# A change to a kernel

A Trainium2 kernel in raw Bass. Each change is traced through the code before it is run; then its result is given, and at the end why.

## The inputs

From the reference program:

~~~python
D_MODEL = 1024
BATCH = 1
SEQ = 256
DEPTH = 1
GDN_HEADS = 8
GDN_DK = 128
GDN_DV = 128
GDN_CONV = 4
GDN_CHUNK = 64
DIL_PATTERN = ((128, 1), (512, 4), (2048, 16))
DIL_HEADS_PER_GROUP = 4
DIL_HD = 128
DIL_BLOCK = 128
N_EXPERTS = 64
TOP_K = 8
N_GROUPS = 8
TOPK_GROUPS = 4
D_EXPERT = 256
D_SHARED = 256
ROUTE_SCALE = 2.5
MOE_TOKEN_BLOCK = 512
EPS = 1e-6
GDN_QK_W = GDN_HEADS * GDN_DK
GDN_V_W = GDN_HEADS * GDN_DV
N_DIL_GROUPS = len(DIL_PATTERN)
DIL_HEADS = N_DIL_GROUPS * DIL_HEADS_PER_GROUP
DIL_W = DIL_HEADS * DIL_HD
DIL_OUT_W = DIL_HEADS_PER_GROUP * DIL_HD
SPLIT_WIDTHS = (GDN_QK_W, GDN_QK_W, GDN_V_W, GDN_V_W, GDN_HEADS, GDN_HEADS,
                DIL_W, DIL_W, DIL_W, D_MODEL, D_MODEL)
IN_W = sum(SPLIT_WIDTHS)
SPLIT_OFFSETS = tuple(sum(SPLIT_WIDTHS[:i + 1]) for i in range(len(SPLIT_WIDTHS) - 1))
DEPTH_2 = 2
N_MIXERS = 2
N_META = 16
N_HEADS = 8
HEAD_DIM = D_MODEL // (2 * N_HEADS)
V_DIM = 2 * HEAD_DIM
CONV_WIDTH = 3
CONV_GROUPS = 8
def setup_inputs(seed=0):
    out = dict(first_inputs(seed))
    for name, value in second_inputs(seed + 1).items():
        if name != "x":
            out[name + "_2"] = value
    return out
def setup_inputs(seed=0):
    import zlib
    import numpy as np
    out = dict(_drawn_inputs(seed))
    spreads = {}
    factors = {'dil_q_norm_g': 3.562, 'dil_k_norm_g': 3.084}
    for name, (base, spread) in spreads.items():
        noise = np.random.default_rng([zlib.crc32(name.encode()), seed]).standard_normal(out[name].shape)
        drawn = base * np.exp(spread * noise) if base else spread * noise
        out[name] = __import__('jax').numpy.asarray(drawn.astype(out[name].dtype))
    for name, factor in factors.items():
        out[name] = (out[name] * factor).astype(out[name].dtype)
    return out
~~~

## The kernel

This version passes the check below. Parts that the changes do not touch are left out, as marked.

~~~python
from contextlib import ExitStack
import concourse.bass as bass
import numpy as np
from concourse import mybir
ALU = mybir.AluOpType
ACT = mybir.ActivationFunctionType
AX = mybir.AxisListType
F32 = mybir.dt.float32
F32R = mybir.dt.float32r
P = 128
D = 1024
KB = 8
T = 256
# ... lines 14 to 19 left out
NE = 64
# ... lines 21 to 27 left out
NDENSE = 12
LANES = 4
CAP = P // LANES
NQUAD = (NE - NDENSE) // LANES
NROW = NE - NDENSE
LAST = NQUAD - 1
# ... lines 34 to 45 left out
    at, out = 0, {}
# ... lines 47 to 121 left out
    at, before, count, held, touched, dense = {}, {}, [0] * RAW, [None] * RAW, list(range(-RAW, 0)), ("w_eg", "w_eu", "w_ed")
# ... lines 123 to 130 left out
        elif key not in EARLY:
# ... lines 132 to 152 left out
USED = used_counts()
# ... lines 154 to 157 left out
    at, out = {"A": 0, "D": 0, "P": 0}, {}
# ... lines 159 to 164 left out
HI = {"mix": 0, "ffn": 1, "att": 2, "mlp0": 3, "conv": 4, "mlp1": 5}
LOWS = ["DDDDDDDD"] * 6
def low_counts():
    at, out = {"D": 0, "P": 0}, {}
# ... lines 169 to 181 left out
    at, out = {"evA": 0, "evD": 0}, {}
# ... lines 183 to 191 left out
def weave(mains, side, num, den, head=0):
# ... lines 193 to 213 left out
def event_tables():
    lists = {
# ... lines 216 to 221 left out
        "nrm_act": [x for p in range(4) for x in (f"sq{p}0", f"sq{p}1", f"std{p}")],
        "nrm_dve": [("qn", p, j) for p in range(4) for j in range(2)],
        "dil_pe": [("sum", i) for i in range(12)],
# ... lines 225 to 252 stand in the diff
    }
    for d in range(2):
        lists[f"delta{d}_pe"] = [(x, r) for r in range(2) for x in
                                 ["kk", "gb", "qk", "atb", ("tb", 0), ("tb", 1)]
# ... lines 257 to 265 left out
        lists[f"delta{d}_pool"] = [(x, r) for r in range(2) for x in
                                   ["A0", "M0", ("UO", 2), ("qd", 0), ("qd", 1)] + [("UO", s) for s in LV[1:]]
                                   + [("yl", 0), ("yl", 1)]]
        lists[f"da{d}_pe"] = [(x, r) for r in range(2) for i in range(2) for x in
                              [("sc", i)] + [("tr", i, j) for j in range(i + 1)] + [("pv", i)]]
        lists[f"da{d}_act"] = [(x, r) for r in range(2) for i in range(2) for x in
                               [("ex", i)] + [("pt", i, j) for j in range(i + 1)] + [("yh", i)]]
        lists[f"da{d}_dve"] = [(x, r) for r in range(2) for i in range(2) for x in
                               [("ms", i, j) for j in range(i + 1)] + [("nm", i), ("pw", i), ("yl", i)]]
# ... lines 275 to 287 left out
    lists.update(att_pe=pe, att_act=act, att_dve=dve, att_pool=pool)
# ... lines 289 to 299 left out
    at, out = {"act": 0, "dve": 0}, {}
# ... lines 301 to 307 left out
        self.e, self.S, self.own, self.n, self.seen, self.made = e, S, own, 0, {}, {}
    def wait_ge(self, name, value):
        if name in EVT:
            value = EVT[name][value]
        if self.seen.get(name, 0) < value:
            self.e.wait_ge(self.S[name], value)
            self.seen[name] = value
    def then_inc(self, ins, name, event=None):
        self.made[name] = self.made.get(name, 0) + 1
        if event is not None:
            want = EVT[name][event] if name in EVT else event
            assert want == self.made[name], (name, event, want, self.made[name])
        ins.then_inc(self.S[name], 1)
    def chain(self, ins):
        ins.then_inc(self.S[self.own], 1)
        self.n += 1
# ... lines 324 to 326 left out
def program(nc, ins, out):
# ... lines 328 to 330 left out
    with ctx:
        def sb(name, cols, dt=F32, scope=ctx):
            return scope.enter_context(nc.sbuf_tensor(name, [P, cols], dt))[:, :]
        def sbr(name, cols, scope=ctx):
            return sb(name + "_h", cols, F32R, scope), sb(name + "_l", cols, F32R, scope)
        S = {}
# ... lines 337 to 346 left out
        ps = [ctx.enter_context(nc.psum_tensor(f"ps{i}", [P, 512], F32))[:, :] for i in range(8)]
# ... lines 348 to 362 left out
        SV = [sb(f"sms{i}", 8) for i in range(12)]
# ... lines 364 to 377 left out
        ident, ones, eps = cn("ident"), cn("ones"), cn("eps")
        sd, sg = ExitStack(), ExitStack()
# ... lines 380 to 419 left out
        mk = rt[:, 384:512].rearrange("p (t e) -> p t e", t=2)
# ... lines 421 to 428 left out
        mks = sb("mks", 2 * NROW, scope=sr).rearrange("p (t e) -> p t e", t=2)
# ... lines 430 to 436 left out
        num = sb("num", 64, mybir.dt.int32, sx)
        src = sb("src", 3 * NQUAD, mybir.dt.int32, sx)
        cms = sb("cms", 128, scope=sx).rearrange("p (t e) -> p t e", t=2)
# ... lines 440 to 446 left out
        DG = sb("dg", T, scope=sx).rearrange("p (t n) -> p t n", t=2)
        SEL = sb("sel", 512, F32R, sx).rearrange("p (t n) -> p t n", t=2)
        ST = [sb(f"selt{i}", 256, F32R, sx) for i in range(2)]
        HG = scr[:, 0:2048].rearrange("p (k n) -> p k n", k=KB)
        AP, CWB = scr[:, 2048:2304], scr[:, 2304:2560]
# ... lines 452 to 464 left out
        PP = [sb(f"pp{i}", 832, scope=sa).rearrange("p (c k) -> p c k", c=2) for i in range(2)]
# ... lines 466 to 509 left out
        LAYER = [(XL, LATE), (X0, T)]
        SCOL = {"x": X0, "r1": X0, "d1": X0}
        SBANK = {"x": 7, "r1": 2, "r2": 3, "m0": 4, "a0": 5, "d0": 4, "b0": 5, "m1": 4, "a1": 5, "d1": 4}
# ... lines 513 to 518 stand in the diff
        def half_raw(u):
            key = SPLIT[u // 2]
            slot, landed = PLACE[key]
# ... lines 522 to 530 left out
        def finished(i):
            q, n = divmod(i, 3)
            return (("gt", q, 1), ("up", q, 1), ("dn", q, 1, 1))[n]
# ... lines 534 to 541 left out
        def sync_engine(e):
            w = Eng(e, S, "act")
            def of_place(name, p):
                w.wait_ge("rt_dve", "num")
                return ins[name][e.value_load(num[0:1, p:p + 1], min_val=0, max_val=NE - 1)]
            def free_ring(key):
                if key[0] == "piece":
                    w.wait_ge("quad_pe", finished(key[1]))
# ... lines 550 to 555 left out
            def load_paired(key):
                i, j = divmod(PAIRED[key], LANES)
                w.wait_ge("rt_pe", "cs")
# ... lines 559 to 561 left out
                if i >= 2:
                    w.wait_ge("quad_pe", finished(i - 2))
                e.dma_start(BUF[i % 2][:, j * 2048:(j + 1) * 2048], of_place("w" + key[0][1:], key[1])).then_inc(S[f"lane{i % 2}"], 16)
            def load(m):
# ... lines 566 to 576 left out
                if name in ("w_eg", "w_eu", "w_ed"):
                    src = ins[{"w_eg": "w_sg", "w_eu": "w_su", "w_ed": "w_sd"}[name]] if n == NE else of_place(name, n)
                else:
                    src = ins[name][n]
# ... lines 581 to 613 left out
        def tensor_engine(e):
            w = Eng(e, S, "act")
            def mm(o, a, b, start=True, stop=True, skip=False):
                return e.matmul(o, a, b, start=start, stop=stop, skip_group_check=skip)
# ... lines 618 to 622 left out
            def tr(o, a, n=P):
# ... lines 624 to 626 left out
            def proj(u, o, inst, k0, k1, c=X0):
                for k in range(k0, k1):
                    w.wait_ge("wl", u + 1)
                    w.wait_ge(*HLV[inst, k])
                    ins_ = mm3(o, blk(u, k), hx(k, c), k == 0, k == KB - 1)
                return ins_
# ... lines 633 to 734 left out
            def spread(p, j):
                bk = ps[4 if j and p < 2 else 2]
                w.wait_ge("nrm_act", f"std{p}")
                if j and p >= 2:
                    w.wait_ge("nrm_dve", ("qn", p, 0))
                for c in range(4):
                    t = mm(bk[:, c * P:(c + 1) * P], SV[0][:, 4 * j + c:4 * j + c + 1].to_broadcast([P, P]), ident)
                w.then_inc(t, "nrm_pe", ("spr", p, j))
# ... lines 743 to 1017 left out
            def logits(k):
                w.wait_ge("low", 2)
                w.wait_ge(*HLV[HI["ffn"], k])
                t = mm3(ps[3][0:64, 0:T], tuple(x[:, 64 * k:64 * k + 64] for x in wr_), hx(k), k == 0, k == KB - 1)
                if k == KB - 1:
                    w.then_inc(t, "rt_pe", "lg")
            def by_token(n):
                i, part, half = n // 4, n // 2 % 2, n % 2
                if n >= 4:
                    w.wait_ge("rt_act", ("ht", n - 4))
                for j in range(4):
                    t = tr(ps[4 + n % 4][:, j * P:(j + 1) * P], f32(H[part][:, 4 * half + j, META + i * P:META + (i + 1) * P]))
                w.then_inc(t, "rt_pe", ("ht", n))
            def count_tokens():
                w.wait_ge("rt_dve", "sel")
# ... lines 1033 to 1036 left out
                w.then_inc(t, "rt_pe", "cnt")
            def number_experts():
                w.wait_ge("rt_dve", "perm")
                w.then_inc(mm(ps[1][0:1, 128:192], ck("num", 64), perm), "rt_pe", "num")
                for i in range(2):
                    t = tr(ps[3][0:64, 256 + i * P:256 + (i + 1) * P], cmb[:, i, :])
                w.then_inc(t, "rt_pe", "cT")
            def sort_weights():
                w.wait_ge("rt_dve", "num")
                w.wait_ge("rt_act", "cT")
                for i in range(2):
                    t = mm(ps[1][:, 192 + 64 * i:256 + 64 * i], CT[0:64, i * P:(i + 1) * P], perm)
                w.then_inc(t, "rt_pe", "cs")
            def rank_tokens():
                w.wait_ge("rt_dve", "mk")
                n = NROW
                mm(ps[3][:, 0:n], cn("tri"), mks[:, 0, :])
                mm(ps[3][:, n:2 * n], ones, mks[:, 0, :], True, False)
                mm(ps[3][:, n:2 * n], cn("tri"), mks[:, 1, :], False, True)
                mm(ps[3][:, 2 * n:3 * n], ones, mks[:, 0, :], True, False)
                w.then_inc(mm(ps[3][:, 2 * n:3 * n], ones, mks[:, 1, :], False, True), "rt_pe", "rk")
            def moe():
                def down(i, m):
                    h = HALF["w_ed", DENSE[i]]
                    w.wait_ge("wl", h + m + 1)
                    w.wait_ge("moe_pool", ("al", i))
                    if i == 0:
                        w.wait_ge("rt_act", ("ht", 7))
                    for b in range(4):
                        k = 4 * m + b
                        for f in range(2):
                            x = mm3(region(k), blk(h + m, b, P, 512 * f), tuple(a[:, f * T:(f + 1) * T] for a in AR),
                                    i == 0 and k % 2 == 0 and f == 0, False, True)
                    w.then_inc(x, "used", USED[h + m])
                def gate(i, f, k0=0, k1=8):
                    g = HALF["w_eg", DENSE[i]]
                    if i:
                        w.wait_ge("moe_act", ("si", i - 1))
                    if i >= 2:
                        w.wait_ge("quad_act", ("gp", i - 1, 2))
# ... lines 1077 to 1088 stand in the diff
                        w.wait_ge("quad_act", ("gp", q, n - 2))
                    elif q and n:
# ... lines 1091 to 1096 stand in the diff
                            for a in HT:
                                c = i * 1024 + k * P
# ... lines 1099 to 1115 stand in the diff
                    if n == 0:
                        if q:
                            w.wait_ge("quad_dve", ("yl", q - 1, 1, r))
                        w.wait_ge("quad_act", ("gp", q, 3))
                    else:
                        w.wait_ge("quad_act", ("si", q, r))
                    sem, landed, x = piece(q, n)
                    if r:
                        w.wait_ge("quad_act", ("cp", q, n))
                        w.wait_ge("quad_dve", ("cp", q, n))
# ... lines 1126 to 1132 left out
                    w.then_inc(t, "quad_pe", (("gt", "up")[n], q, r))
                def turn(q, r):
                    w.wait_ge("quad_dve", ("a", q, r))
                    for f in range(2):
                        t = tr(ps[1 + 2 * r][:, f * P:(f + 1) * P], AP[:, f * P:(f + 1) * P])
                    w.then_inc(t, "quad_pe", ("at", q, r))
                def down_lanes(q, r, m):
                    sem, landed, x = piece(q, 2)
                    if r:
                        w.wait_ge("quad_dve", ("yl", q, 0, m))
                        w.wait_ge("quad_act", ("cp", q, 2))
                        w.wait_ge("quad_dve", ("cp", q, 2))
                    else:
                        w.wait_ge("quad_act", ("at", q, 1) if m else ("at", q, 0))
                        w.wait_ge(sem, landed)
                    for f in range(2):
                        for j in range(LANES):
# ... lines 1150 to 1164 stand in the diff
                    gate(0, 0, k, k + 1)
                gate(0, 1, 0, 2)
                w.wait_ge("rt_act", "lc")
                for i in range(2):
                    t = tr(ps[1][:, i * 64:(i + 1) * 64], CT[0:64, i * P:(i + 1) * P], 64)
                w.then_inc(t, "rt_pe", "tr")
                gate(0, 1, 2, 8)
                up(0, 0)
                count_tokens()
# ... lines 1174 to 1183 stand in the diff
                gate(1, 0)
# ... lines 1185 to 1197 stand in the diff
                        up(d, 0)
                    gate_lanes(q, 0, 1)
                    gate_lanes(q, 1, 0)
                    if q:
                        up(d, 0)
                    up(d, 1)
# ... lines 1204 to 1212 left out
                    down(d, 0)
                    if d < LAST:
                        down(d, 1)
                    down_lanes(q, 1, 0)
                    down_lanes(q, 1, 1)
                    if d < LAST:
# ... lines 1219 to 1236 stand in the diff
                if n < 6:
                    w.wait_ge("rm", 8)
                else:
                    w.wait_ge("ph_dve", n - 1)
                return ps[n % 2]
            def project_first():
                us = [HALF["w_in2", 4 * j] + m for j in range(2) for m in range(2)]
                for step in range(KB + 4):
                    for n, u in enumerate(us):
# ... lines 1246 to 1248 left out
                        w.wait_ge(*HLV[HI["att"], k])
# ... lines 1250 to 1256 left out
                for k in range(KB):
                    w.wait_ge(*SQV[SI["r2"], k])
                    w.then_inc(mm(ps[SBANK["r2"]][:, 0:L], ones, MT[:, k, :], k == 0, k == KB - 1), "ssum", 8 * SI["r2"] + k + 1)
# ... lines 1260 to 1284 left out
            def project_heads(p):
                for j in range(2):
                    for m in range(2):
# ... lines 1288 to 1291 left out
                        w.then_inc(proj(u, bk[:, 0:L], HI["att"], 4, 8, ALLT), "used", USED[u])
# ... lines 1293 to 1514 left out
        def scalar_engine(e):
# ... lines 1516 to 1533 left out
            def copy(o, i):
                return act(o, i, ACT.Copy)
            def split(v):
                if v >= NHALF:
                    return
                slot, landed, x = half_raw(v)
                w.wait_ge(f"raw{slot}", landed)
                if v >= NS:
                    w.wait_ge("used", USED[v - NS])
                w.then_inc(copy(WHL[0][:, (v % NS) * 1024:(v % NS + 1) * 1024], x), "wh", v + 1)
# ... lines 1544 to 1730 left out
            def dil_attention(s):
# ... lines 1732 to 1735 left out
                for i in range(2):
# ... lines 1737 to 1740 left out
                    for q in range(i + 1):
                        w.wait_ge(pe, (("tr", i, q), r))
                        j0, j1 = 512 * q, min(n, 512 * q + 512)
                        w.then_inc(copy(PT[d][:, j0:j1], (y, x)[q][:, 0:j1 - j0]), me, (("pt", i, q), r))
                    yield
                    w.wait_ge(pe, (("pv", i), r))
                    w.then_inc(copy(YB[0][:, s, i * P:(i + 1) * P], (x, y)[i][:, 0:P]), me, (("yh", i), r))
# ... lines 1748 to 1757 left out
            def up_dil():
                h = HALF["w_up_dil", 0]
                advance(h)
                for n in range(4):
# ... lines 1762 to 1764 left out
                    w.then_inc(copy(YH[0][:, 2 * n:2 * n + 2, :], GB[:, 2 * n:2 * n + 2, :]), "mgh", n + 1)
            def w_out():
                for u in range(4):
# ... lines 1768 to 1771 left out
                    if u == 2:
                        w.wait_ge("wr", 16)
                        w.then_inc(copy(wr_[0], wrr), "wrh", 1)
# ... lines 1775 to 1780 left out
            def moe():
                def gated(i):
# ... lines 1783 to 1786 left out
                    w.then_inc(act(AF, ps[0], ACT.Silu), "moe_act", ("si", i))
                def high(i):
                    w.wait_ge("moe_dve", ("t2", i))
                    if i:
                        w.wait_ge("used", USED[HALF["w_ed", DENSE[i - 1]] + 1])
                    w.then_inc(copy(AR[0], AF), "moe_act", ("ah", i))
                def gathered(q, n):
                    w.wait_ge("quad_pe", ("g", q, n))
# ... lines 1795 to 1808 stand in the diff
                        w.wait_ge("quad_dve", ("a", q - 1, r))
                    w.then_inc(act(AG[r], ps[1 + 2 * r][:, 0:T], ACT.Silu), "quad_act", ("si", q, r))
                def spread(q):
# ... lines 1812 to 1818 stand in the diff
                        w.wait_ge("quad_pe", ("dn", q - 1, r, 1))
                    w.then_inc(copy(ATP[r], m2(ps[1 + 2 * r][:, 0:T])), "quad_act", ("at", q, r))
                def rows(q, r, m):
                    w.wait_ge("quad_pe", ("dn", q, r, m))
                    if q:
                        w.wait_ge("quad_pe", ("sc", q - 1, r))
                    w.then_inc(copy(YP[r][0][:, m * 512:(m + 1) * 512], ps[1 + 2 * m]), "quad_act", ("yh", q, r, m))
                g, u, dn = (HALF[n, NE] for n in ("w_eg", "w_eu", "w_ed"))
                e.preload_act_table(ACT.Sigmoid)
                w.wait_ge("rt_pe", "lg")
                w.then_inc(copy(CT[0:64, :], ps[3][0:64, 0:T]), "rt_act", "lc")
                w.wait_ge("rt_pe", "tr")
                w.then_inc(act(sco, ps[1][:, 0:128].rearrange("p (t e) -> p t e", t=2), ACT.Sigmoid), "rt_act", "sg")
# ... lines 1832 to 1835 left out
                def by_token(n):
                    i, part, half = n // 4, n // 2 % 2, n % 2
# ... lines 1838 to 1847 stand in the diff
                split(g + 6)
                split(g + 7)
                gated(1)
                for n in range(4):
                    gathered(0, n)
# ... lines 1853 to 1865 stand in the diff
                    silu(q, 1)
                    second(q, 1, at)
# ... lines 1868 to 1874 left out
                    second(q, 2, at)
                    gathered(q + 1, 2)
                    gathered(q + 1, 3)
                    if d < LAST:
                        split(dn + 2)
                        split(dn + 3)
# ... lines 1881 to 1902 stand in the diff
                    w.then_inc(act(MT[:, k, :], R[:, k, :], ACT.Square), *SQV[SI["r2"], k])
                log_exp()
# ... lines 1905 to 1928 left out
            def exponentials(r, d):
                pb, sv, dn = PP[d], SV[2 + d], SV[4 + d]
# ... lines 1931 to 1939 left out
            def turned(r, d):
                x, y = ps[2 + 4 * d:4 + 4 * d]
                w.wait_ge("att_pe", ("tr", r, d))
# ... lines 1943 to 1945 left out
                w.then_inc(copy(PA[d][:, 256:640], y[:, 0:384]), "att_act", ("pt", r, d))
            def turned_few(r):
# ... lines 1948 to 1950 left out
                w.then_inc(copy(PA[0][0:16, 640:644], ps[6][0:16, 0:4]), "att_act", ("qt", r))
            def high_heads(r, d):
                w.wait_ge("att_dve", ("on", r, d))
                w.then_inc(copy(OT[0][:, 2 * r + d, XL], OF[d]), "att_act", ("oh", r, d))
# ... lines 1955 to 2142 left out
        def vector_engine(e):
# ... lines 2144 to 2146 left out
            def ts(o, a, s, op):
                return e.tensor_scalar(o, a, s, None, op)
            def stt(o, a, s, b, op0, op1):
                return e.scalar_tensor_tensor(out=o, in0=a, scalar=s, in1=b, op0=op0, op1=op1)
            def split(v):
                if v >= NHALF:
                    return
                _, _, x = half_raw(v)
                w.wait_ge("wh", v + 1)
                c = slice((v % NS) * 1024, (v % NS + 1) * 1024)
                w.then_inc(tt(WHL[1][:, c], x, f32(WHL[0][:, c]), ALU.subtract), "wl", v + 1)
# ... lines 2158 to 2472 left out
            def route():
# ... lines 2474 to 2514 left out
                w.then_inc(ts(sel, sel, 2 * BIG, ALU.is_equal), "rt_dve", "sel")
                w.wait_ge("rt_dve", "sel")
# ... lines 2517 to 2527 left out
                w.then_inc(t, "rt_dve", "cmb")
                w.settle()
            def order_experts():
                w.wait_ge("ck", 16)
                w.wait_ge("rt_pe", "cnt")
# ... lines 2533 to 2535 left out
                w.chain(ts(above, nrow[0:64, :], ncol, ALU.is_gt))
                w.settle()
                w.chain(e.tensor_reduce(place, above, AX.X, ALU.add))
                w.settle()
# ... lines 2540 to 2554 stand in the diff
                w.wait_ge("rt_dve", "mk")
                w.wait_ge("rt_pe", "rk")
                w.chain(tt(VQ[:, 0, 0:2, :], mks, ps[3][:, 0:2 * n].rearrange("p (t e) -> p t e", t=2), ALU.mult))
                cnt = ps[3][:, 2 * n:3 * n].rearrange("p (q j) -> p j q", j=LANES)
                has, a3, no, na3, bc, back, fore, off, part = (MQ[:, 0:3], MQ[:, 3], MQ[:, 4:7], MQ[:, 7], MQ[:, 8], MQ[:, 9], MQ[:, 10], MQ[:, 11:14], MQ[:, 14])
                w.chain(ts(has, cnt[:, 1:4], float(CAP), ALU.is_gt))
                do(ts(a3, cnt[:, 0], 3.0 * CAP, ALU.is_gt))
# ... lines 2562 to 2567 left out
                sv = src.rearrange("p (q n) -> p n q", n=3)
                w.chain(ts(sv[:, 0], has[:, 0], 2048.0, ALU.mult))
                w.chain(ts(sv[:, 1], has[:, 1], 4096.0, ALU.mult))
                w.then_inc(ts(sv[:, 2], part, 2048.0, ALU.mult), "rt_dve", "src")
# ... lines 2572 to 2574 left out
                do(ts(off[:, 1], off[:, 1], float(CAP), ALU.add))
                do(stt(off[:, 2], bc, -float(CAP), off[:, 1], ALU.mult, ALU.add))
                do(ts(off[:, 2], off[:, 2], float(CAP), ALU.add))
# ... lines 2578 to 2602 left out
                w.then_inc(t, "rt_dve", "sid")
            def moe():
                router = route()
                def product(i):
                    w.wait_ge("moe_act", ("si", i))
# ... lines 2608 to 2610 left out
                    w.then_inc(tt(AF, AF, ps[2], ALU.mult), "moe_dve", ("t2", i))
                def choose(q):
                    if q:
                        w.wait_ge("quad_pe", ("st", q - 1))
                    w.wait_ge("rt_dve", "sid")
                    for i in range(2):
                        t = tt(SEL[:, i, :].rearrange("p (r j n) -> p r j n", r=2, j=LANES),
                               ck("place").unsqueeze(1).unsqueeze(1).to_broadcast([P, 2, LANES, CAP]),
                               sid[:, i, :, LANES * q:LANES * q + LANES].unsqueeze(3).to_broadcast([P, 2, LANES, CAP]), ALU.is_equal)
                        if i == 0:
# ... lines 2621 to 2635 stand in the diff
                               ck("lane").unsqueeze(1).unsqueeze(1).to_broadcast([P, 2, 2, LANES]), ALU.mult))
                    w.settle()
                    w.then_inc(e.tensor_reduce(wcol, tmp.rearrange("p (r x) -> p r x", r=2), AX.X, ALU.add), "quad_dve", ("w", q))
                    for r in range(2):
                        t = ts(ST[r], ck("token"), tk[:, r:r + 1], ALU.is_equal)
                        if r == 0:
                            w.chain(t)
                    w.then_inc(t, "quad_dve", ("t", q))
                def product_lanes(q, r):
                    w.wait_ge("quad_act", ("si", q, r))
                    w.wait_ge("quad_pe", ("up", q, r))
                    w.wait_ge("quad_dve", ("w", q))
                    if r:
                        w.wait_ge("quad_pe", ("at", q, 0))
                    elif q:
                        w.wait_ge("quad_pe", ("at", q - 1, 1))
                    w.then_inc(stt(AP, AG[r], wcol[:, r:r + 1], ps[1 + 2 * r][:, T:2 * T], ALU.mult, ALU.mult), "quad_dve", ("a", q, r))
                def rows(q, r, m):
                    c = slice(m * 512, (m + 1) * 512)
                    w.wait_ge("quad_act", ("yh", q, r, m))
                    if q:
                        w.wait_ge("quad_pe", ("sc", q - 1, r))
                    w.then_inc(tt(YP[r][1][:, c], ps[1 + 2 * m], f32(YP[r][0][:, c]), ALU.subtract), "quad_dve", ("yl", q, r, m))
                g, u, dn = (HALF[n, NE] for n in ("w_eg", "w_eu", "w_ed"))
                drain(router)
# ... lines 2661 to 2681 stand in the diff
                    second(q, 1, at)
                    product(d)
                    product_lanes(q, 1)
                    rows(q, 0, 0)
                    second(q, 2, at)
                    rows(q, 0, 1)
                    if d < LAST:
                        split(dn + 2)
                        split(dn + 3)
# ... lines 2691 to 2711 stand in the diff
                    if j:
                        w.wait_ge("rm", j)
                        low_of(HI["att"], j - 1, ALLT, lambda k: n2[:, 0, k:k + 1])
                w.wait_ge("rm", KB)
                low_of(HI["att"], KB - 1, ALLT, lambda k: n2[:, 0, k:k + 1])
# ... lines 2717 to 2721 left out
            def values(p, i):
# ... lines 2723 to 2728 left out
                w.then_inc(ts(VV[0:nq, i, p * 256:(p + 1) * 256], bk[0:nq, 0:256], SV[8][0:nq, i:i + 1], ALU.mult), "ph_dve", 7 * p + 5 + i)
            def project_first():
# ... lines 2731 to 2754 left out
                w.then_inc(ts(lm[:, 2:3], lm[:, 2:3], -LAM0, ALU.add), "lam_dve", "lam")
# ... lines 2756 to 2815 left out
            def weights(r, d):
                pb, dn = PP[d], SV[4 + d]
# ... lines 2818 to 3259 left out
def kernel(**inputs):
# ... lines 3261 to 3284 left out
    down = lambda w: w.reshape(-1, 2, P, 2, 512).transpose(0, 2, 3, 1, 4).reshape(-1, P, 2048)
# ... lines 3286 to 3308 left out
    ins = {k[3:]: nc.dram_tensor(k, v.shape, F32, kind="ExternalInput").ap() for k, v in arrays.items()}
# ... lines 3310 to 3314 left out
~~~

## The check

Each version is built for the chip and then run in the instruction-level simulator with its race detector on. The run must end, and the outputs must be finite and agree with the reference within bounds. A version can fail by a data race, a semaphore race, a deadlock, NaN or inf, wrong values, a read of memory that it has not written, or a refusal by the build. The simulator fills memory that was never written with NaN and refuses most reads of bytes that still belong to an earlier tile.

## Change 1, to the kernel above

~~~diff
--- before.py
+++ after.py
@@ -225,29 +225,30 @@
         "dil_act": [("std", i) for i in range(12)],
         "dil_dve": [("qn", i) for i in range(12)],
         "dil_pool": [("sq", i) for i in range(12)],
-        "rt_pe": ["lg", "tr", "cnt"] + [("ht", n) for n in range(4)] + ["num", "cT"] + [("ht", n) for n in range(4, 8)] + ["cs", "rk"],
-        "rt_act": ["lc", "sg"] + [("ht", n) for n in range(4)] + ["cT"] + [("ht", n) for n in range(4, 8)],
+        "rt_pe": ["lg", "tr", "cnt"] + [("ht", n) for n in range(4)] + ["num", "cT", "cs"] + [("ht", n) for n in range(4, 8)] + ["rk"],
+        "rt_act": ["lc", "sg"] + [("ht", n) for n in range(3)] + ["cT"] + [("ht", n) for n in range(3, 8)],
         "rt_dve": ["sel", "cmb", "perm", "num", "cs", "mk", "src", "sid"],
         "moe_pe": [("tr", k) for k in range(KB)],
         "moe_act": [x for i in range(NDENSE + 1) for x in (("si", i), ("ah", i))],
         "moe_dve": [("t2", i) for i in range(NDENSE + 1)],
         "moe_pool": [("al", 0)] + [x for i in range(1, NDENSE + 1) for x in (("dg", i), ("wt", i), ("al", i))],
         "quad_pe": [("g", 0, n) for n in range(4)]
-                   + [x for q in range(LAST) for x in [("gt", q, 0)] + ([("sc", q - 1, 1)] if q else [])
-                      + [("st", q), ("gt", q, 1), ("up", q, 0), ("at", q, 0), ("up", q, 1), ("g", q + 1, 0), ("g", q + 1, 1), ("at", q, 1),
+                   + [x for q in range(LAST) for x in ([("gt", q, 0), ("sc", q - 1, 1), ("st", q)] if q else [("st", q), ("gt", q, 0)])
+                      + [("gt", q, 1), ("up", q, 0), ("at", q, 0), ("up", q, 1), ("g", q + 1, 0), ("g", q + 1, 1), ("at", q, 1),
                          ("dn", q, 0, 0), ("dn", q, 0, 1), ("g", q + 1, 2), ("g", q + 1, 3), ("dn", q, 1, 0), ("dn", q, 1, 1)]
                       + ([("sc", q, 0)] if q + 1 < LAST else [])]
-                   + [("gt", LAST, 0), ("sc", LAST - 1, 0), ("sc", LAST - 1, 1), ("st", LAST), ("gt", LAST, 1), ("up", LAST, 0), ("at", LAST, 0),
-                      ("up", LAST, 1), ("at", LAST, 1), ("dn", LAST, 0, 0), ("dn", LAST, 0, 1), ("sc", LAST, 0), ("dn", LAST, 1, 0), ("dn", LAST, 1, 1)],
+                   + [("gt", LAST, 0), ("sc", LAST - 1, 0), ("st", LAST), ("gt", LAST, 1), ("up", LAST, 0), ("sc", LAST - 1, 1), ("at", LAST, 0),
+                      ("up", LAST, 1), ("at", LAST, 1), ("dn", LAST, 0, 0), ("dn", LAST, 0, 1), ("dn", LAST, 1, 0), ("sc", LAST, 0), ("dn", LAST, 1, 1)],
         "quad_act": [("gp", 0, n) for n in range(4)]
-                    + [x for q in range(LAST) for x in [("cp", q, 0), ("si", q, 0), ("cb", q), ("si", q, 1), ("cp", q, 1), ("at", q, 0),
+                    + [x for q in range(LAST) for x in ([("cp", q, 0), ("si", q, 0), ("cb", q)] if q else [("cb", q), ("cp", q, 0), ("si", q, 0)]) + [("si", q, 1), ("cp", q, 1), ("at", q, 0),
                                                        ("gp", q + 1, 0), ("gp", q + 1, 1), ("at", q, 1), ("yh", q, 0, 0), ("yh", q, 0, 1),
                                                        ("cp", q, 2), ("gp", q + 1, 2), ("gp", q + 1, 3), ("yh", q, 1, 0), ("yh", q, 1, 1)]]
                     + [("cp", LAST, 0), ("si", LAST, 0), ("si", LAST, 1), ("cp", LAST, 1), ("at", LAST, 0), ("at", LAST, 1),
                        ("yh", LAST, 0, 0), ("yh", LAST, 0, 1), ("cp", LAST, 2), ("yh", LAST, 1, 0), ("yh", LAST, 1, 1)],
         "quad_dve": [("s", 0)]
-                    + [x for q in range(NQUAD) for x in [("cp", q, 0), ("w", q), ("t", q)] + ([("s", q + 1)] if q < LAST else [])
-                       + [("a", q, 0), ("cp", q, 1), ("a", q, 1), ("yl", q, 0, 0), ("cp", q, 2), ("yl", q, 0, 1), ("yl", q, 1, 0), ("yl", q, 1, 1)]],
+                    + [x for q in range(NQUAD) for x in (([("cp", q, 0), ("w", q)] + ([("t", q), ("s", q + 1)] if q < LAST else [])) if q
+                                                        else [("w", q), ("t", q), ("s", q + 1), ("cp", q, 0)])
+                       + [("a", q, 0), ("cp", q, 1)] + ([] if q < LAST else [("t", q)]) + [("a", q, 1), ("yl", q, 0, 0), ("cp", q, 2), ("yl", q, 0, 1), ("yl", q, 1, 0), ("yl", q, 1, 1)]],
         "lam_act": ["ex"],
         "lam_dve": ["sum", "lam"],
     }
@@ -513,6 +514,8 @@
         DENSE = [NE] + list(range(NDENSE))
         def gather_bank(q, n):
             return ps[(0 if q else 1) + 2 * (n % 2)]
+        def place_bank(q):
+            return ps[2 if q else 0]
         def region(k):
             return ps[4 + k // 2][:, (k % 2) * T:(k % 2 + 1) * T]
         FIRST2 = [2, 4, 5, 6]
@@ -1077,12 +1080,16 @@
                     t = proj(g + f, ps[0][:, f * T:(f + 1) * T], HI["ffn"], k0, k1)
                     if k1 == KB:
                         w.then_inc(t, "used", USED[g + f])
-                def up(i, f):
+                def up(i, f, k0=0, k1=8):
                     u = HALF["w_eu", DENSE[i]]
-                    if i:
+                    if i > 1:
                         w.wait_ge("quad_act", ("cb", i - 1))
                         w.wait_ge("quad_dve", ("w", i - 1))
-                    w.then_inc(proj(u + f, ps[2][:, f * T:(f + 1) * T], HI["ffn"], 0, 8), "used", USED[u + f])
+                    elif i:
+                        w.wait_ge("moe_dve", ("t2", 0))
+                    t = proj(u + f, ps[2][:, f * T:(f + 1) * T], HI["ffn"], k0, k1)
+                    if k1 == KB:
+                        w.then_inc(t, "used", USED[u + f])
                 def gather(q, n):
                     w.wait_ge("quad_dve", ("s", q))
                     if n >= 2:
@@ -1091,6 +1098,7 @@
                         w.wait_ge("moe_dve", ("t2", q))
                     elif q:
                         w.wait_ge("moe_act", ("si", q))
+                        w.wait_ge("quad_act", ("cb", q - 1))
                     bk = gather_bank(q, n)
                     for k in (2 * n, 2 * n + 1):
                         for i in range(2):
@@ -1099,17 +1107,18 @@
                                 t = mm(bk[:, (k % 2) * 256:(k % 2 + 1) * 256], a[:, c:c + P], SEL[:, i, :], i == 0 and a is HT[0], i == 1 and a is HT[1])
                     w.then_inc(t, "quad_pe", ("g", q, n))
                 def places(q):
+                    bk = place_bank(q)
                     if q:
                         w.wait_ge("quad_act", ("gp", q, 3))
                     else:
-                        w.wait_ge("moe_dve", ("t2", 0))
+                        w.wait_ge("moe_act", ("si", 1))
                     for r in range(2):
                         for i in range(2):
-                            t = mm(ps[2][:, 12 * r:12 * r + 12].rearrange("p (a j) -> p a j", a=3), SEL[:, i, r * P:(r + 1) * P],
+                            t = mm(bk[:, 12 * r:12 * r + 12].rearrange("p (a j) -> p a j", a=3), SEL[:, i, r * P:(r + 1) * P],
                                    CW[:, i, r, :, LANES * q:LANES * q + LANES], i == 0, i == 1)
                     if q < LAST:
                         w.wait_ge("moe_pool", ("dg", q + 1))
-                        t = mm(ps[2][:, T:2 * T], ones, DG.rearrange("p t n -> p (t n)"))
+                        t = mm(bk[:, T:2 * T], ones, DG.rearrange("p t n -> p (t n)"))
                     w.then_inc(t, "quad_pe", ("st", q))
                 def gate_lanes(q, n, r):
                     bk = ps[1 + 2 * r]
@@ -1150,15 +1159,15 @@
                             c, o = slice(CAP * j, CAP * j + CAP), j * 2048 + (2 * m + f) * 512
                             t = mm(ps[1 + 2 * m][c, :], ATP[r][:, f, c], x[:, o:o + 512], f == 0, f == 1, True)
                     w.then_inc(t, "quad_pe", ("dn", q, r, m))
-                def scatter(q, r):
+                def scatter(q, r, k0=0, k1=KB):
                     w.wait_ge("quad_dve", ("t", q))
-                    for k in range(KB):
+                    for k in range(k0, k1):
                         w.wait_ge("quad_dve", ("yl", q, r, k // 4))
                         for a in YP[r]:
                             t = mm(region(k), a[:, k * P:(k + 1) * P], ST[r], False, False, True)
                         if q == LAST and r:
                             w.then_inc(t, "moe_pe", ("tr", k))
-                    if not (q == LAST and r):
+                    if k1 == KB and not (q == LAST and r):
                         w.then_inc(t, "quad_pe", ("sc", q, r))
                 for k in range(KB):
                     logits(k)
@@ -1174,10 +1183,11 @@
                 for n in range(4):
                     by_token(n)
                 number_experts()
+                up(0, 1, 0, 4)
+                sort_weights()
+                up(0, 1, 4, 8)
                 for n in range(4, 8):
                     by_token(n)
-                up(0, 1)
-                sort_weights()
                 rank_tokens()
                 down(0, 0)
                 down(0, 1)
@@ -1185,13 +1195,13 @@
                 gate(1, 1)
                 for n in range(4):
                     gather(0, n)
+                places(0)
                 for q in range(LAST):
                     d = q + 1
                     gate_lanes(q, 0, 0)
                     if q:
                         scatter(q - 1, 1)
-                    places(q)
-                    if q:
+                        places(q)
                         gate(d, 0)
                         gate(d, 1)
                     else:
@@ -1219,18 +1229,19 @@
                         scatter(q, 0)
                 gate_lanes(LAST, 0, 0)
                 scatter(LAST - 1, 0)
-                scatter(LAST - 1, 1)
                 places(LAST)
                 gate_lanes(LAST, 0, 1)
+                down(LAST, 1)
                 gate_lanes(LAST, 1, 0)
-                down(LAST, 1)
+                scatter(LAST - 1, 1)
                 turn(LAST, 0)
                 gate_lanes(LAST, 1, 1)
                 turn(LAST, 1)
                 down_lanes(LAST, 0, 0)
                 down_lanes(LAST, 0, 1)
-                scatter(LAST, 0)
+                scatter(LAST, 0, 0, 4)
                 down_lanes(LAST, 1, 0)
+                scatter(LAST, 0, 4)
                 down_lanes(LAST, 1, 1)
                 scatter(LAST, 1)
             def side_bank(n):
@@ -1795,14 +1806,13 @@
                     if q:
                         w.wait_ge("quad_pe", ("up", q - 1, 1))
                     w.then_inc(copy(HG[:, 2 * n:2 * n + 2, :], m2(gather_bank(q, n))), "quad_act", ("gp", q, n))
-                def sources(q):
+                def source(q):
                     w.wait_ge("rt_dve", "src")
-                    return [e.value_load(src[0:1, 3 * q + n:3 * q + n + 1], min_val=0, max_val=2048 * (n + 1)) for n in (0, 2)]
+                    return e.value_load(src[0:1, 3 * q + 1:3 * q + 2], min_val=0, max_val=2 * 2048)
                 def second(q, n, at):
                     x = piece(q, n)[2]
                     w.wait_ge("quad_pe", (("gt", q, 0), ("up", q, 0), ("dn", q, 0, 1))[n])
-                    w.chain(copy(x[:, 3 * 2048:4 * 2048], x[:, bass.ds(at[1], 2048)]))
-                    w.then_inc(copy(x[:, 2048:2 * 2048], x[:, bass.ds(at[0], 2048)]), "quad_act", ("cp", q, n))
+                    w.then_inc(copy(x[:, 2 * 2048:3 * 2048], x[:, bass.ds(at, 2048)]), "quad_act", ("cp", q, n))
                 def silu(q, r):
                     w.wait_ge("quad_pe", ("gt", q, r))
                     if q:
@@ -1812,7 +1822,7 @@
                     w.wait_ge("quad_dve", ("w", q))
                     if q:
                         w.wait_ge("moe_pool", ("wt", q))
-                    w.then_inc(copy(CWB, ps[2][:, T:2 * T]), "quad_act", ("cb", q))
+                    w.then_inc(copy(CWB, place_bank(q)[:, T:2 * T]), "quad_act", ("cb", q))
                 def turned(q, r):
                     w.wait_ge("quad_pe", ("at", q, r))
                     if q:
@@ -1838,10 +1848,11 @@
                     c = i * 1024 + half * 512
                     w.wait_ge("rt_pe", ("ht", n))
                     w.then_inc(copy(HT[part][:, c:c + 512], ps[4 + n % 4]), "rt_act", ("ht", n))
-                for n in range(4):
+                for n in range(3):
                     by_token(n)
                 w.wait_ge("rt_pe", "cT")
                 w.then_inc(copy(CT[0:64, :], ps[3][0:64, 256:512]), "rt_act", "cT")
+                by_token(3)
                 high(0)
                 for n in range(4, 8):
                     by_token(n)
@@ -1853,13 +1864,17 @@
                 for q in range(LAST):
                     d = q + 1
                     u, dn = HALF["w_eu", q], HALF["w_ed", q]
-                    at = sources(q)
+                    at = source(q)
+                    if q == 0:
+                        spread(q)
+                        split(u)
+                        split(u + 1)
                     second(q, 0, at)
                     silu(q, 0)
-                    spread(q)
-                    split(u)
-                    split(u + 1)
                     if q:
+                        spread(q)
+                        split(u)
+                        split(u + 1)
                         gated(d)
                     split(dn)
                     split(dn + 1)
@@ -1881,22 +1896,22 @@
                     rows(q, 1, 0)
                     rows(q, 1, 1)
                 h = HALF["w_in2", 0]
-                at = sources(LAST)
+                at = source(LAST)
                 second(LAST, 0, at)
                 silu(LAST, 0)
                 silu(LAST, 1)
                 second(LAST, 1, at)
+                split(h)
+                split(h + 1)
                 turned(LAST, 0)
+                split(h + 2)
+                split(h + 3)
                 turned(LAST, 1)
                 rows(LAST, 0, 0)
                 rows(LAST, 0, 1)
                 second(LAST, 2, at)
-                split(h)
-                split(h + 1)
-                split(h + 2)
                 rows(LAST, 1, 0)
                 rows(LAST, 1, 1)
-                split(h + 3)
                 for k in range(KB):
                     w.wait_ge("rm", k + 1)
                     w.then_inc(act(H[0][:, k, ALLT], R[:, k, ALLT], ACT.Copy, scale=n2[:, 0, k:k + 1]), "hh", 8 * HI["att"] + k + 1)
@@ -2540,15 +2555,17 @@
                 w.then_inc(ts(perm, ck("order", 64), place, ALU.is_equal), "rt_dve", "perm")
                 w.wait_ge("rt_pe", "num")
                 w.then_inc(e.tensor_copy(num[0:1, :], ps[1][0:1, 128:192]), "rt_dve", "num")
+            def sorted_weights():
+                w.wait_ge("rt_pe", "cs")
+                w.then_inc(e.tensor_copy(cms, ps[1][:, 192:320].rearrange("p (t e) -> p t e", t=2)), "rt_dve", "cs")
+            def chosen():
+                w.wait_ge("rt_dve", "cs")
+                w.then_inc(ts(mks, cms[:, :, NDENSE:NE], 0.0, ALU.is_gt), "rt_dve", "mk")
             def place_tokens():
                 def do(x):
                     w.chain(x)
                     w.settle()
                 n = NROW
-                w.wait_ge("rt_pe", "cs")
-                w.then_inc(e.tensor_copy(cms, ps[1][:, 192:320].rearrange("p (t e) -> p t e", t=2)), "rt_dve", "cs")
-                w.wait_ge("rt_dve", "cs")
-                w.then_inc(ts(mks, cms[:, :, NDENSE:NE], 0.0, ALU.is_gt), "rt_dve", "mk")
                 w.chain(e.tensor_copy(VQ[:, 0, 2:4, :], cms[:, :, NDENSE:NE]))
                 for t in range(2):
                     w.chain(e.tensor_copy(CW[:, t, :, 2, :], ck("row")[:, t:t + 1].unsqueeze(2).to_broadcast([P, 2, n])))
@@ -2621,21 +2638,26 @@
                             w.chain(t)
                     w.settle()
                     w.then_inc(t, "quad_dve", ("s", q))
-                def source(q):
+                def sources(q):
                     w.wait_ge("rt_dve", "src")
-                    return e.value_load(src[0:1, 3 * q + 1:3 * q + 2], min_val=0, max_val=2 * 2048)
+                    return [e.value_load(src[0:1, 3 * q + n:3 * q + n + 1], min_val=0, max_val=2048 * (n + 1)) for n in (0, 2)]
                 def second(q, n, at):
                     x = piece(q, n)[2]
                     w.wait_ge("quad_pe", (("gt", q, 0), ("up", q, 0), ("dn", q, 0, 1))[n])
-                    w.then_inc(e.tensor_copy(x[:, 2 * 2048:3 * 2048], x[:, bass.ds(at, 2048)]), "quad_dve", ("cp", q, n))
+                    w.chain(e.tensor_copy(x[:, 3 * 2048:4 * 2048], x[:, bass.ds(at[1], 2048)]))
+                    w.then_inc(e.tensor_copy(x[:, 2048:2 * 2048], x[:, bass.ds(at[0], 2048)]), "quad_dve", ("cp", q, n))
                 def placed(q):
-                    x = ps[2][:, 0:24].rearrange("p (r a j) -> p r a j", r=2, a=3)
+                    x = place_bank(q)[:, 0:24].rearrange("p (r a j) -> p r a j", r=2, a=3)
                     w.wait_ge("quad_pe", ("st", q))
                     w.chain(e.tensor_copy(tk, x[:, :, 2, 0]))
                     w.chain(tt(tmp.rearrange("p (r a j) -> p r a j", r=2, a=2), x[:, :, 0:2, :],
                                ck("lane").unsqueeze(1).unsqueeze(1).to_broadcast([P, 2, 2, LANES]), ALU.mult))
                     w.settle()
                     w.then_inc(e.tensor_reduce(wcol, tmp.rearrange("p (r x) -> p r x", r=2), AX.X, ALU.add), "quad_dve", ("w", q))
+                def matched(q):
+                    w.wait_ge("quad_dve", ("w", q))
+                    if q:
+                        w.wait_ge("quad_pe", ("sc", q - 1, 1))
                     for r in range(2):
                         t = ts(ST[r], ck("token"), tk[:, r:r + 1], ALU.is_equal)
                         if r == 0:
@@ -2661,21 +2683,32 @@
                 order_experts()
                 advance(g)
                 advance(g + 1)
+                sorted_weights()
                 product(0)
+                chosen()
                 advance(u)
+                split(g + 6)
+                split(g + 7)
                 place_tokens()
                 choose(0)
-                split(g + 6)
-                split(g + 7)
                 for q in range(LAST):
                     d = q + 1
                     u, dn = HALF["w_eu", q], HALF["w_ed", q]
-                    at = source(q)
-                    second(q, 0, at)
-                    placed(q)
-                    choose(q + 1)
-                    split(u)
-                    split(u + 1)
+                    at = sources(q)
+                    if q == 0:
+                        placed(q)
+                        matched(q)
+                        choose(q + 1)
+                        split(u)
+                        split(u + 1)
+                        second(q, 0, at)
+                    else:
+                        second(q, 0, at)
+                        placed(q)
+                        matched(q)
+                        choose(q + 1)
+                        split(u)
+                        split(u + 1)
                     split(dn)
                     split(dn + 1)
                     product_lanes(q, 0)
@@ -2691,21 +2724,22 @@
                     rows(q, 1, 0)
                     rows(q, 1, 1)
                 h = HALF["w_in2", 0]
-                at = source(LAST)
+                at = sources(LAST)
                 second(LAST, 0, at)
                 placed(LAST)
                 product_lanes(LAST, 0)
                 second(LAST, 1, at)
+                split(h)
+                split(h + 1)
+                matched(LAST)
                 product_lanes(LAST, 1)
+                split(h + 2)
+                split(h + 3)
                 rows(LAST, 0, 0)
                 second(LAST, 2, at)
                 rows(LAST, 0, 1)
-                split(h)
-                split(h + 1)
-                split(h + 2)
                 rows(LAST, 1, 0)
                 rows(LAST, 1, 1)
-                split(h + 3)
                 for j in range(KB):
                     w.wait_ge("moe_pe", ("tr", j | 1))
                     w.then_inc(stt(R[:, j, X0], region(j), mod[:, 40 + j:41 + j], R[:, j, X0], ALU.mult, ALU.add), "rm", j + 1)
~~~

### Trace

1. Hunks in order.
 - Event lists: "cs" moves ahead of ("ht",4..7) in rt_pe; "cT" moves before ("ht",3) in rt_act; quad_pe and quad_dve are reordered for q=0 and LAST=12, quad_act for q=0.
 - `place_bank(q)`: ps[0] for q=0, else ps[2].
 - `up` gains k0/k1, and for i=1 waits on t2 0.
 - `gather(q,0)` also waits on cb q-1.
 - `places` uses the new bank; places(0) waits on si 1.
 - `scatter` gains k0/k1.
 - PE order: sort_weights inside up(0,1), places(0) hoisted, LAST tail reordered.
 - ACT: `source`/`second` copy lane 2 only; spread(0) goes first; splits of h move.
 - DVE: `sorted_weights`, `chosen`, `sources`, `second` (lanes 3 and 1), `matched`; order changed.

2. rt lists. PE emits ht0..3, num, cT, cs, ht4..7, rk, as listed. ACT emits lc, sg, ht0..2, cT, ht3, then `high(0)`, ht4..7, as listed. DVE emits cs (sorted_weights), mk (chosen), src, sid, as listed. The assert in `then_inc` holds.

3. Does the early sort deadlock? `sort_weights` waits on rt_dve num and rt_act cT. ACT reaches cT after ht0..2, which PE has already issued. DVE then waits on cs, which precedes up(0,1,4,8), then runs product(0), which needs up(0,1). PE continues without waiting on DVE until ht4 (rt_act ht0) and rank_tokens (mk). DVE reaches mk after product(0), which waits on ACT si 0. In the old order product(0) also stood before everything in place_tokens, so the weights of up(0,1) come from `advance(g)` and `advance(g + 1)` or earlier, which still precede. No cycle.

4. Banks there. cs writes ps[1][:,192:320] after num is copied out of ps[1] (wait on rt_dve num). rank_tokens writes ps[3] after mk, which follows cs, which followed rt_act cT, so ACT's read of ps[3] is over. gather(0,0) enters ps[1] after s 0, later than cs on DVE. The half-finished group of up(0,1) sits in ps[2] columns 256:512; the sort matmuls go to ps[1], a different zero region, so no bit of ps[2] is cleared.

5. `load_paired` waits on `w.wait_ge("rt_pe", "cs")`, now released before ht4..7 and the end of up(0,1). Could BUF overwrite something these read? They read H and the WHL ring, which gate(1,..) and later proj calls still read. H and WHL therefore cannot be dead memory for BUF. HT is read by every gather. Further waits in that function are left out.

6. places(0) in ps[0]. Earlier user: gate(1,0), gate(1,1), read by ACT in `act(AF, ps[0], ACT.Silu)` with si 1; places(0) waits on exactly that. ACT runs gated(1) before gathered(0,0), so si 1 does not depend on places. dg 1 comes from Pool right after al 0 in its list. SEL and CW: s 0 was waited on by gather(0,0), after sid.

7. Readers of ps[0]: DVE placed(0) after st 0, event w 0; ACT spread(0) waits on w 0, so the two do not read the bank together. Next writer is gather(1,0) in ps[0]: it waits on s 1, after w 0 on DVE, and on the new cb 0. Both readers are closed. gate(2,0) comes later and waits on gp(1,2), after cb 0.

8. ps[2]: up(1,0) waits on t2 0, the reader of up(0,..). For i=1 no st data is in ps[2] any more. gather(1,1) waits on t2 1. places(1) waits on gp(1,3). up(2,0) waits on cb 1 and w 1. Middle q=6: up(7) waits on cb 6 and w 6; gather(7,1) waits on t2 7. LAST: places(12) waits on gp(12,3), and no `up` follows.

9. quad lists.
 - PE q=0: st, gt00, gt01, up00, ... agrees.
 - q=1: gt, sc(0,1), st agrees.
 - LAST: gt0, sc(11,0), st, gt1, up0, sc(11,1), at0, up1, at1, dn00, dn01, dn10, sc(12,0), dn11. `scatter(LAST, 0, 0, 4)` has k1=4 and gives no event; `scatter(LAST, 0, 4)` gives sc(12,0). It agrees.
 - ACT: q=0 cb, cp, si; q=1 cp, si, cb; LAST has no cb. It agrees.
 - DVE: q=0 w, t, s, cp; q=1 cp, w, t, s; LAST cp0, w, a0, cp1, t, a1, yl00, cp2, yl01, yl10, yl11. It agrees.

10. `used` counts: down(12,1) moves only past lane work, and up(0,1) past token work; the order of used increments is unchanged, so the USED asserts hold.

11. Swap of the copies. Old: ACT lane 3, then lane 1; DVE lane 2. New: DVE lane 3, then lane 1; ACT lane 2. Indices 3q+0 and 3q+2 have maxima 2048 and 6144, 3q+1 has 4096; they match `sv`. Lane 3 may read lane 1, which is written next by the same engine. The Trainium skill gives VectorE a strict FIFO queue in which the next op does not start until the pipe empties, and its stale-read warning concerns read-after-write; this is write-after-read. Could lane 3 read lane 2 (offset 4096) while the other engine copies lane 2? `part` is partly hidden, but any such cross-engine overlap is the same pair with the engines exchanged, and the kernel above passes. For a 2-port copy the Trainium skill warns of partial overlap; here source and destination are identical or disjoint by whole 2048 blocks. PE waits on both cp events, so the consumer side is covered.

12. ST lifetimes. matched(q) rewrites ST[0] and ST[1]; last readers are scatter(q-1,0) and scatter(q-1,1). The wait is `("sc", q - 1, 1)`, after sc(q-1,0) in every list. tk is read in matched after w, and no placed comes between.

13. Cycle in the tail? matched(12) waits on sc(11,1). PE issues it after up(12,0), needing t 11 and yl(11,1,*), both past. turn(12,0) needs a(12,0), before matched. gate_lanes(12,1,1) needs cp1 of both engines, before the splits. turn(12,1) needs a(12,1), after matched and split(h+1). rows(12,1,*) waits on sc(11,1), past. scatter(12,0,0,4) waits on t 12 and yl(12,0,0). All are reachable.

14. Earlier split(h..h+3): slot reuse waits at most on used of units before h, since the old program ran split(h+3) before rm, which project needs. Those include down(12,1), now ahead of up(12,0), hence ahead of the splits. The raw slots come from a hidden PLACE; a deadlock would need the first w_in2 loads to wait on dn(12,1,1). The printed lines do not show this, and an age-ordered ring makes it unlikely.

15. split(u), split(u+1) before cp(0,0): PE's up(1,0) precedes gate_lanes(0,0,1), which needs cp(0,0). If the hidden else branch holds up(1,0), as `if q: up(d, 0)` later implies, that raw load could never depend on gt(0,1). split(g+6) before place_tokens needs ACT's split after ht7 and high(0), both reachable once product(0) is done.

16. Weighing: no fault is established. The riskiest new access is gather(1,0) overwriting ps[0] after places(0); `w.wait_ge("quad_act", ("cb", q - 1))` with the s 1 wait closes it. The residual risk is the hidden ring placement in the tail. The forecast is a pass.

Verdict before the run: it passes the check (chance of passing: 87 in 100).

### Result

The version passed the check. It also gave the right result on a Trainium2 chip.

## Why change 1 passed

A near version failed with a data race:

~~~text
RaceCondition: Single-core race (core 0)
READ(selt1) without proper synchronization with prior op WRITE(selt1) which is DVE instruction #1009, but this READ is only synchronized with DVE instructions through #1004.
Prior Instruction I-19685 : DVE TensorScalarPtr out=[dt.float32r@selt1_set:[[256, 128], [1, 256]]] in=[dt.float32@kck_set+168:[[424, 128], [1, 256]], dt.float32@tk_set+1:[[2, 128], [1, 1]]] op0=AluOpType.is_equal reverse0=False op1=AluOpType.bypass reverse1=False apply_transpose=False is_tensor_scalar_addr=False is_scalar_tensor_tensor=False is_tensor_tensor_scan=False negate_second_output=False  update:S[s_quad_dve]++1
[cut]
~~~

From that version to this one:

~~~diff
--- before.py
+++ after.py
@@ -247,7 +247,7 @@
                        ("yh", LAST, 0, 0), ("yh", LAST, 0, 1), ("cp", LAST, 2), ("yh", LAST, 1, 0), ("yh", LAST, 1, 1)],
         "quad_dve": [("s", 0)]
-                    + [x for q in range(NQUAD) for x in ([("cp", q, 0), ("w", q), ("t", q)] + ([("s", q + 1)] if q < LAST else []) if q
+                    + [x for q in range(NQUAD) for x in (([("cp", q, 0), ("w", q)] + ([("t", q), ("s", q + 1)] if q < LAST else [])) if q
                                                         else [("w", q), ("t", q), ("s", q + 1), ("cp", q, 0)])
-                       + [("a", q, 0), ("cp", q, 1), ("a", q, 1), ("yl", q, 0, 0), ("cp", q, 2), ("yl", q, 0, 1), ("yl", q, 1, 0), ("yl", q, 1, 1)]],
+                       + [("a", q, 0), ("cp", q, 1)] + ([] if q < LAST else [("t", q)]) + [("a", q, 1), ("yl", q, 0, 0), ("cp", q, 2), ("yl", q, 0, 1), ("yl", q, 1, 0), ("yl", q, 1, 1)]],
         "lam_act": ["ex"],
         "lam_dve": ["sum", "lam"],
@@ -2655,4 +2655,8 @@
                     w.settle()
                     w.then_inc(e.tensor_reduce(wcol, tmp.rearrange("p (r x) -> p r x", r=2), AX.X, ALU.add), "quad_dve", ("w", q))
+                def matched(q):
+                    w.wait_ge("quad_dve", ("w", q))
+                    if q:
+                        w.wait_ge("quad_pe", ("sc", q - 1, 1))
                     for r in range(2):
                         t = ts(ST[r], ck("token"), tk[:, r:r + 1], ALU.is_equal)
@@ -2694,4 +2698,5 @@
                     if q == 0:
                         placed(q)
+                        matched(q)
                         choose(q + 1)
                         split(u)
@@ -2701,4 +2706,5 @@
                         second(q, 0, at)
                         placed(q)
+                        matched(q)
                         choose(q + 1)
                         split(u)
@@ -2726,4 +2732,5 @@
                 split(h)
                 split(h + 1)
+                matched(LAST)
                 product_lanes(LAST, 1)
                 split(h + 2)
~~~

The weakest place is `ST` in the tail. `scatter(LAST - 1, 1)` now stands after `places(LAST)`. Before the change it stood ahead of it, so `w.wait_ge("quad_pe", ("st", q))` in `placed` also proved that the scatter had read `ST`. For q from 1 to 11 that order remains; for q = 12 it is gone. `matched` restores it with `w.wait_ge("quad_pe", ("sc", q - 1, 1))`, and the call at LAST comes after `second(LAST, 1, at)`.

In the near version the `ST` writes followed the `w` reduce directly, with no such wait. The message names a write of selt1 by `is_equal` on DVE, #1009, and a read covered only through #1004. The code fits: `gate_lanes(LAST, 0, 1)` waits for DVE's `cp`. After that `cp` DVE issues the `tk` copy, the product, the reduce, `ST[0]` and `ST[1]`: five instructions, 1004 + 5 = 1009. The reader is the matmul on `ST[r]` in `scatter(LAST - 1, 1)`: the two versions differ in no PE line, and this scatter waits only for `t` and `yl` of q = 11, while `scatter(LAST, 1)` waits for `t` of q = 12. It could have taken the new selection for the old rows.

The rule comes from code and message: a wait on a PE event covers only PE work issued up to it. Wrong values on a chip from the near version: not run.

The trace in hindsight. The forecast was right. Step 12 decided it: it names `ST`, its last readers and the `sc` wait. Step 11 is false at "the next op does not start until the pipe empties": the vector page adds that a next op that is not held starts earlier, so this alone does not order the lane 3 read before the lane 1 write. Step 16 is false at "The riskiest new access is gather(1,0)": the near run shows it was the `ST` write at q = 12. Step 3 is false where it counts `rt_act` ht0 as a wait on DVE: ACT makes that event. Step 15 is false at "the hidden else branch": the kernel prints `up(d, 0)` under that `else:`, ahead of `gate_lanes(q, 0, 1)`. Steps 3, 5, 14 and 15 rest on left-out lines or a guess about weight slots and loads, and step 11 on the partly hidden `part`. The passes settle the deadlock doubts of 14 and 15 for this version.

To carry over. When a reader on one engine is moved past the event that another engine's overwrite waits for, check that the overwrite now waits for the reader's own event or a later one of the reader's engine, above all in the last trip, where the order differs from the loop.
